# A change to a kernel

A Trainium2 kernel in raw Bass for eight cores. Each change is traced through the code before it is run; then its result is given, and at the end why.

## The inputs

From the reference program:

~~~python
D_MODEL = 1024
BATCH = 1
SEQ = 16384
DEPTH = 1
W_A = 3 * D_MODEL // 2
CONV_K = 3
CHUNK = 128
DH_B = 128
H_B = D_MODEL // DH_B
W_B = H_B * DH_B
D_FF = 4 * D_MODEL
N_PROJ = 3 * W_A + 2 * W_B + 2 * D_MODEL
LN_EPS = 1e-5
ALPHA = (2.0 * DEPTH) ** 0.25
BETA = (8.0 * DEPTH) ** -0.25
OFF_BA = 0
OFF_CA = OFF_BA + W_A
OFF_HA = OFF_CA + W_A
OFF_UB = OFF_HA + W_A
OFF_VB = OFF_UB + W_B
OFF_GA = OFF_VB + W_B
OFF_GB = OFF_GA + D_MODEL
kernel_name = "hybrid_shortconv_gmlp_deepnorm_encoder"
def setup_inputs(seed: int = 0) -> dict:
    key = jax.random.key(seed)
    ks = jax.random.split(key, 20)
    L = DEPTH
    def nrm(k, shape, scale):
        return jax.random.normal(k, shape, jnp.float32) * scale
    return {
        "x": nrm(ks[0], (BATCH, SEQ, D_MODEL), 1.0),
        "w_in": nrm(ks[1], (L, D_MODEL, N_PROJ), D_MODEL ** -0.5),
        "b_gate": nrm(ks[2], (L, 2 * D_MODEL), 0.02),
        "conv_w": nrm(ks[3], (L, CONV_K, W_A), CONV_K ** -0.5),
        "v_norm_g": 1.0 + nrm(ks[4], (L, W_B), 0.02),
        "v_norm_b": nrm(ks[5], (L, W_B), 0.02),
        "w_s": nrm(ks[6], (L, H_B, CHUNK, CHUNK), CHUNK ** -0.5),
        "b_s": 1.0 + nrm(ks[7], (L, H_B, CHUNK), 0.02),
        "w_pa": nrm(ks[8], (L, W_A, D_MODEL), W_A ** -0.5),
        "w_pb": nrm(ks[9], (L, W_B, D_MODEL), W_B ** -0.5),
        "w_o": nrm(ks[10], (L, D_MODEL, D_MODEL), BETA * D_MODEL ** -0.5),
        "ln1_g": 1.0 + nrm(ks[11], (L, D_MODEL), 0.02),
        "ln1_b": nrm(ks[12], (L, D_MODEL), 0.02),
        "w_ff1": nrm(ks[13], (L, D_MODEL, D_FF), BETA * D_MODEL ** -0.5),
        "w_ff2": nrm(ks[14], (L, D_FF, D_MODEL), BETA * D_FF ** -0.5),
        "ln2_g": 1.0 + nrm(ks[15], (L, D_MODEL), 0.02),
        "ln2_b": nrm(ks[16], (L, D_MODEL), 0.02),
    }
~~~

## The kernel

This version passes the check below. Parts that the changes do not touch are left out, as marked.

~~~python
import numpy as np
import concourse.bass as bass
import concourse.mybir as mybir
from concourse.bass_utils import run_bass_kernel_spmd
from contextlib import ExitStack
F32 = mybir.dt.float32
BF16 = mybir.dt.bfloat16
AF = mybir.ActivationFunctionType
ALU = mybir.AluOpType
NCORES = 8
D = 1024
SEQ = 16384
TOK = SEQ // NCORES
T = 1024
ST = TOK // T
# ... lines 16 to 20 left out
NS = 8
# ... lines 22 to 24 left out
N_WARM = 10
CV_CW0, CV_CW1, CV_CW2, CV_BGA, CV_BGB, CV_VG, CV_VB = 0, 12, 24, 36, 44, 52, 60
# ... lines 27 to 32 stand in the diff
        blocks.append((name, k0, nk, cols))
        return len(blocks) - 1
    p = {"A": [None] * 6, "U": [None] * 4, "YZ": [], "F1": [], "F2": []}
# ... lines 36 to 49 left out
    for g in range(4):
        c = ((g * 256, 256),)
        p["YZ"].append((
            add("w_pa", 0, 6, c),
            add("w_pa", 6, 6, c),
            add("w_in", 0, 8, ((OFF_GA + g * 256, 256),)),
            add("w_pb", 0, 8, c),
# ... lines 57 to 67 stand in the diff
def ab_no(st, ca, half):
    return (st * 12 + ca) * 2 + half
def y_no(st, oc, name, half):
    at = ("ya", "ga", "yb", "gb").index(name)
    return st * 64 + oc * 8 + (half * 4 + at if oc == 7 else at * 2 + half)
def gate_no(st, oc, name, half):
    at = ("ga", "gb").index(name)
    return st * 32 + oc * 4 + (half * 2 + at if oc == 7 else at * 2 + half)
def f1_no(st, fc, half):
    return st * 64 + (half * 16 + fc if fc < 16 else 32 + (fc - 16) * 2 + half)
V_SLOTS = {(5, 0): 0, (5, 2): 1, (6, 0): 2, (6, 1): 3, (6, 2): 4, (7, 0): 5, (7, 1): 6, (7, 2): 7}
V_AT = {tt: at for at, tt in V_SLOTS.items()}
def side_bank(st, at):
    ca, slot = at
# ... lines 82 to 85 left out
    if (ca, slot) in V_SLOTS:
# ... lines 87 to 94 left out
    for ca in range(0 if st else 4, 12):
# ... lines 96 to 101 left out
        for half in range(2):
# ... lines 103 to 107 left out
    for oc in range(8):
        for name, half in (Y_ORDER_END if oc == 7 else Y_ORDER):
# ... lines 110 to 113 left out
def f1_steps():
    for half in range(2):
        for fc in range(16):
            yield fc, half
# ... lines 118 to 125 stand in the diff
    "M3": ((0, 1, 1, False),),
    "M2": ((1, 0, 1, True), (1, 1, -1, True)),
# ... lines 128 to 133 left out
def into_done(st, m, t):
# ... lines 135 to 137 left out
    if st == ST - 1 and (m == "M7" or (m, t) == ("M1", 3)):
        n += 1
# ... lines 140 to 151 stand in the diff
O_HALO_BANKS = (2, 2, 1, 2)
SCALE_AT = {0: 1, 1: 2, 3: 3, 2: 4}
def block_uses():
    uses = {}
    for g, (lo, hi, b) in enumerate(W_PLAN["A"]):
        uses[lo] = uses[hi] = ("ch", g, 0)
        uses[b] = ("b", g, 0)
    for g, u in enumerate(W_PLAN["U"]):
        uses[u] = ("u", g, 0)
    for g, ids in enumerate(W_PLAN["YZ"]):
        for i, name in zip(ids, ("ya", "ya", "ga", "yb", "gb")):
            uses[i] = (name, g, 0)
# ... lines 164 to 171 stand in the diff
    nc = bass.Bass("TRN2", target_bir_lowering=False)
    x_d = nc.dram_tensor("x", [TOK, D], F32, kind="ExternalInput").ap()
    xh_d = nc.dram_tensor("xhT", [128, ST * 16], F32, kind="ExternalInput").ap()
    xT_d = nc.dram_tensor("xT", [ST * 1024, T], F32, kind="ExternalInput").ap()
# ... lines 176 to 182 stand in the diff
    bs_d = nc.dram_tensor("bsrow", [1, 1024], F32, kind="ExternalInput").ap()
    g2_d = nc.dram_tensor("ln2g", [1, 1024], F32, kind="ExternalInput").ap()
# ... lines 185 to 188 left out
    with ExitStack() as es:
        def sb(name, shape, dt):
            return es.enter_context(nc.sbuf_tensor(name, shape, dt))
        def sem(name):
            return es.enter_context(nc.semaphore(name))
        def sems(name, n):
            return [sem(f"{name}{i}") for i in range(n)]
        regP = sb("regP", [128, 32768], BF16)
        regQ = sb("regQ", [128, 8192], F32)
        regR = sb("regR", [128, 8, TW], BF16)
        ring = sb("ring", [128, NS, 2048], BF16)
        bigW = sb("bigW", [128, 8, 1024], BF16)
        t4 = [sb(f"t4_{i}", [128, 1032], F32) for i in range(5)]
        t2 = [sb(f"t2_{i}", [128, 512], F32) for i in range(4)]
# ... lines 203 to 209 stand in the diff
        hy = sb("hy", [128, 4, 4], F32)
# ... lines 211 to 213 left out
        st1 = [sb(f"st1_{i}", [128, 8], F32) for i in range(8)]
        st2 = [sb(f"st2_{i}", [128, 24], F32) for i in range(8)]
        junk2 = sb("junk2", [128, 8], F32)
        ps = es.enter_context(nc.psum_tensor("ps", [128, 8, 512], F32))
# ... lines 218 to 220 left out
        z_sb = regP[:, 20480:28672].rearrange("p (k n) -> p k n", k=8)
        hid = regP[:, 0:32768].rearrange("p (k n) -> p k n", k=32)
# ... lines 223 to 233 stand in the diff
        cvs = [rq[4 + (ca + 2) % 4] for ca in range(4)]
        par = [rq[i // 2][:, (i % 2) * 512:(i % 2 + 1) * 512] for i in range(8)]
        wsf, bsr = rq[6], rq[7]
        l_sw = sems("l_sw", 2)
        l_w0 = [sems("l_w0a", len(W_PIECES[0])), sems("l_w0b", len(W_PIECES[1]))]
        l_xT = sems("l_xT", 8)
        l_slot = sems("l_slot", NS)
        l_fslot = sems("l_fslot", NS)
        l_wide = sem("l_wide")
# ... lines 243 to 255 stand in the diff
        d_zero, d_cast, d_spill, d_col, d_halo = sem("d_zero"), sem("d_cast"), sem("d_spill"), sem("d_col"), sem("d_halo")
        d_ch, d_tap, d_a, d_cc, d_vst = sem("d_ch"), sem("d_tap"), sem("d_a"), sem("d_cc"), sem("d_vst")
        d_m, d_bb, d_gate, d_z = sem("d_m"), sem("d_bb"), sem("d_gate"), sem("d_z")
        d_o, d_var, d_mid, d_xbf, d_hid, d_aff = sem("d_o"), sem("d_var"), sem("d_mid"), sem("d_xbf"), sem("d_hid"), sem("d_aff")
        d_pre, d_x = sem("d_pre"), sem("d_x")
        d_f2, d_st2, d_agg, d_eps, d_rec, d_n1, d_n2 = sem("d_f2"), sem("d_st2"), sem("d_agg"), sem("d_eps"), sem("d_rec"), sem("d_n1"), sem("d_n2")
# ... lines 262 to 269 stand in the diff
            return ring[:, i % NS, 0:nk * ncol].rearrange("p (k n) -> p k n", k=nk)
        def freed(i):
# ... lines 272 to 280 left out
                return pe_u, st * 16 + 4 * g + 4
# ... lines 282 to 288 stand in the diff
            def _(e):
                def group(bank, pairs, done=None, n=512, o=0):
# ... lines 291 to 293 left out
                        i.then_inc(done, 1)
# ... lines 295 to 301 stand in the diff
                        j, half, kind = gi // 4, gi // 2 % 2, gi % 2
                        return e.matmul(ps[:, gi, :], lhsT=first[s][kc // 4][:, kc % 4, kind * 256 + j * 128:kind * 256 + (j + 1) * 128],
# ... lines 304 to 374 left out
                    for k in range(8):
                        ca, half, bank = k // 2, k % 2, O_BANKS[k]
# ... lines 377 to 400 left out
                def stage_a(st):
                    for kind, a, b in a_steps(st):
                        if kind == "third":
# ... lines 404 to 406 left out
                            ilo, ihi, _ = W_PLAN["A"][ca // 2]
                            lo, hi = block(st, ilo), block(st, ihi)
                            bank = 2 * (t % 2)
# ... lines 410 to 429 left out
                        elif kind == "b":
                            ca, half = a, b
                            ib = W_PLAN["A"][ca // 2][2]
                            W = block(st, ib)
# ... lines 434 to 440 left out
                        elif kind == "v":
                            tt = a
                            ts = slice(tt * 128, (tt + 1) * 128)
                            bank = side_bank(st, V_AT[tt])
# ... lines 445 to 468 left out
                        elif kind == "su":
# ... lines 470 to 472 left out
                            at = (8 + h // 2, h % 2 * 2 + half)
                            bank = side_bank(st, at)
# ... lines 475 to 492 left out
                def stage_y(st):
                    for oc, name, half in y_steps():
                        ids = W_PLAN["YZ"][oc // 2]
                        js = slice((oc % 2) * 128, (oc % 2 + 1) * 128)
                        hs = slice(half * 512, (half + 1) * 512)
                        bank = 2 * ("ya", "ga", "yb", "gb").index(name) + half
# ... lines 499 to 510 left out
                        elif name == "yb":
# ... lines 512 to 518 left out
                            W = block(st, ids[3])
                            group(bank, [(W[:, k, js], bb_sb[:, k, hs]) for k in range(8)], pe_y)
                        else:
# ... lines 522 to 530 left out
                            W = block(st, ig)
                            group(bank, [(W[:, k, js], xT[:, k, hs]) for k in range(8)], pe_y)
                def stage_o(st):
                    e.wait_ge(l_wide, 32 * st + 32)
                    for tt in range(8):
                        ts = slice(tt * 128, (tt + 1) * 128)
                        bank = 2 * (tt % 4)
# ... lines 538 to 549 left out
                def stage_f1(st):
                    for fc, half in f1_steps():
                        n = f1_no(0, fc, half)
                        ib = W_PLAN["F1"][fc // 2]
                        W = block(st, ib)
# ... lines 555 to 561 left out
                        else:
                            e.wait_ge(a_relu, st * 64 + n - 7)
                        group(n % 8, [(W[:, kc, (fc % 2) * 128:(fc % 2 + 1) * 128], x1T[:, kc, half * 512:(half + 1) * 512]) for kc in range(8)], pe_f1)
                def stage_f2(st):
                    for g, m in enumerate(F2_ORDER):
# ... lines 567 to 594 stand in the diff
                for st in range(ST):
# ... lines 596 to 601 left out
            def _(e):
# ... lines 603 to 697 left out
                def stage_y(st):
                    for oc, name, half in y_steps():
                        if name in ("ya", "yb"):
                            continue
                        at = ("ga", "gb").index(name)
                        bank = 2 + 4 * at + half
                        e.wait_ge(pe_y, y_no(st, oc, name, half) + 1)
                        if oc == 0:
                            e.wait_ge(d_bb, st * 16 + 16)
                        else:
                            e.wait_ge(d_z, st * 16 + (oc - 1) * 2 + half + 1)
                        e.activation(out=t2[2 * at + half][:], in_=ps[:, bank, :], func=AF.Sigmoid,
                                     bias=colv[:, (CV_BGA, CV_BGB)[at] + oc:(CV_BGA, CV_BGB)[at] + oc + 1]).then_inc(a_sig, 1)
                def stage_o(st):
                    for tt in range(8):
                        e.wait_ge(d_o, st * 8 + tt + 1)
                        e.activation(out=st1[tt][:, 1:2], in_=st1[tt][:, 0:1], func=AF.Copy, scale=-1.0 / D).then_inc(a_neg, 1)
                        e.wait_ge(a_neg, st * 8 + tt + 1)
                        e.activation(out=junk, in_=rq[tt], func=AF.Square, bias=st1[tt][:, 1:2], accum_out=st1[tt][:, 2:3]).then_inc(a_sq, 1)
                def stage_f1(st):
                    for fc, half in f1_steps():
                        n = f1_no(st, fc, half)
                        e.wait_ge(pe_f1, n + 1)
                        if n % 64 < 4:
                            e.wait_ge(d_z, st * 16 + 16)
                        else:
                            e.wait_ge(d_hid, n - 3)
                        e.activation(out=t2[n % 4][:], in_=ps[:, n % 8, :], func=AF.Relu).then_inc(a_relu, 1)
                opening()
                for st in range(ST):
# ... lines 728 to 730 left out
                    stage_f1(st)
# ... lines 732 to 738 stand in the diff
                            else:
# ... lines 740 to 742 left out
            def _(e):
                def taps(ca, hc, cv, n):
                    e.scalar_tensor_tensor(out=cv[:, 0:1024], in0=hc[:, 0:1024], scalar=colv[:, CV_CW0 + ca:CV_CW0 + ca + 1], in1=cv[:, 0:1024], op0=ALU.mult, op1=ALU.add).then_inc(d_tap, 1)
                    e.wait_ge(d_tap, 2 * n + 1)
                    e.scalar_tensor_tensor(out=cv[:, 0:1024], in0=hc[:, 2:1026], scalar=colv[:, CV_CW2 + ca:CV_CW2 + ca + 1], in1=cv[:, 0:1024], op0=ALU.mult, op1=ALU.add).then_inc(d_tap, 1)
# ... lines 748 to 797 left out
                def norm2(st, tt):
# ... lines 799 to 804 left out
                    e.scalar_tensor_tensor(out=rq[tt], in0=rq[tt], scalar=st2[tt][:, 18:19], in1=g2rep, op0=ALU.subtract, op1=ALU.mult).then_inc(d_n1, 1)
# ... lines 806 to 810 left out
                        e.wait_ge(p_ln2, n + 1)
# ... lines 812 to 827 stand in the diff
                            ca, i = a, b
# ... lines 829 to 833 left out
                            e.tensor_tensor(out=hc[:, o:o + THIRD], in0=ps[:, 2 * (t % 2) + 1, 0:THIRD], in1=hc[:, o:o + THIRD], op=ALU.mult).then_inc(d_ch, 1)
# ... lines 835 to 860 left out
                        elif kind == "su":
# ... lines 862 to 864 left out
                            bank = side_bank(st, (8 + h // 2, h % 2 * 2 + half))
# ... lines 866 to 868 left out
                            e.scalar_tensor_tensor(out=m[:].rearrange("p (c i) -> p c i", c=4), in0=ps[:, bank, :].rearrange("p (c i) -> p c i", c=4),
                                                   scalar=colv[:, CV_VG + h:CV_VG + h + 1], in1=Cc[:, h:h + 1, :].broadcast_to([128, 4, 128]),
                                                   op0=ALU.mult, op1=ALU.add).then_inc(d_m, 1)
                            e.wait_ge(d_m, n + 1)
                            e.wait_ge(a_gu, n + 1)
                            e.tensor_tensor(out=bb_sb[:, h, half * 512:(half + 1) * 512], in0=m[:], in1=gu[:], op=ALU.mult).then_inc(d_bb, 1)
                def stage_y(st):
                    for oc, name, half in y_steps():
                        if name in ("ya", "yb"):
                            continue
                        at = ("ga", "gb").index(name)
                        n = gate_no(st, oc, name, half)
# ... lines 881 to 891 stand in the diff
                        n = st * 8 + tt
                        if what == "mid":
# ... lines 894 to 896 left out
                            e.tensor_scalar(out=s1[:, 3:4], in0=s1[:, 2:3], scalar1=1.0 / D, scalar2=LN_EPS, op0=ALU.mult, op1=ALU.add).then_inc(d_var, 1)
                            e.scalar_tensor_tensor(out=rq[tt], in0=rq[tt], scalar=s1[:, 1:2], in1=g1[:, 0:1024], op0=ALU.add, op1=ALU.mult).then_inc(d_mid, 1)
                        else:
                            e.wait_ge(p_ln1, n + 1)
                            e.wait_ge(d_mid, n + 1)
# ... lines 902 to 908 stand in the diff
                def stage_o(st):
                    for tt in range(8):
                        ln1(st, O_EARLY[tt])
                        r3 = rq[tt].rearrange("p (a b) -> p a b", a=2)
                        bank = 2 * (tt % 4)
                        e.wait_ge(l_x[tt], 16 * st + 16)
                        e.wait_ge(pe_o, st * 8 + tt + 1)
                        e.scalar_tensor_tensor(out=r3, in0=r3, scalar=ALPHA, in1=ps[:, bank:bank + 2, :], op0=ALU.mult, op1=ALU.add, accum_out=st1[tt][:, 0:1]).then_inc(d_o, 1)
                def stage_f1(st):
                    for fc, half in f1_steps():
                        n = f1_no(st, fc, half)
                        e.wait_ge(a_relu, n + 1)
                        if (fc, half) == (31, 0):
                            e.wait_ge(a_sq, st * 8 + 8)
# ... lines 923 to 937 stand in the diff
                        for j, (rows, col, sign, first) in enumerate(F2_INTO[m]):
                            tt = 4 * rows + t
                            cs = slice(col * 512 + c, col * 512 + c + w)
                            if first:
                                e.wait_ge(d_aff, st * 8 + tt + 1)
# ... lines 943 to 946 left out
                            e.scalar_tensor_tensor(out=r, in0=r, scalar=ALPHA if first else 1.0, in1=p,
                                                   op0=ALU.mult, op1=ALU.add if sign > 0 else ALU.subtract).then_inc(d_f2, 1)
# ... lines 949 to 1017 left out
            def _(e):
                def load_first(s, c):
# ... lines 1020 to 1022 left out
                    e.dma_start(out=ring[:, 3 * s + k0 // 4, o:o + n * 512], in_=w0_d[r0:r0 + n * 128, :].rearrange("(p k) n -> p (k n)", k=n)).then_inc(l_w0[s][c], 16)
                def load_xT(st, kc):
# ... lines 1025 to 1043 stand in the diff
                                     ("w", 1, 4), ("w", 1, 5)):
                        if kind == "w":
# ... lines 1046 to 1053 left out
                    for s in range(2):
                        for n, gi in enumerate(g for g in (O_FIRST, O_SECOND)[s] if g % 2):
                            j, half = gi // 4, gi // 2 % 2
                            c = hcs[2 * s + j][:, 1 + half * 512:513 + half * 512]
                            e.wait_ge(d_col, 8 * s + (O_FIRST, O_SECOND)[s].index(gi) + 1)
                            e.tensor_tensor(out=c, in0=c, in1=par[4 * s + 2 * j + half], op=ALU.mult).then_inc(p_mul, 1)
                    load_block(0 + NS)
                    load_wide(0)
                    e.dma_start(out=wsTb[:], in_=wsT_d.rearrange("p (h i) -> p h i", h=8)).then_inc(l_ws, 16)
                    load_block(1 + NS)
# ... lines 1064 to 1069 stand in the diff
                    for kind, a, b in a_steps(st):
                        if kind == "third" and a % 2 and b == 2:
                            load_block(o + W_PLAN["A"][a // 2][0])
                            load_block(o + W_PLAN["A"][a // 2][1])
# ... lines 1074 to 1083 stand in the diff
                            s = stat[tt]
                            e.wait_ge(d_vst, n + 3)
                            e.tensor_scalar(out=s[:, 14:15], in0=s[:, 13:14], scalar1=LN_EPS, scalar2=1.0, op0=ALU.add, op1=ALU.mult).then_inc(p_v, 1)
# ... lines 1087 to 1089 left out
                            e.tensor_scalar(out=s[:, 21:22], in0=s[:, 12:13], scalar1=s[:, 15:16], scalar2=-1.0, op0=ALU.mult, op1=ALU.mult).then_inc(p_v, 1)
# ... lines 1091 to 1095 left out
                def stage_y(st):
                    o = st * NBLK + NS
                    for oc, name, half in y_steps():
                        if oc % 2 and half:
                            pa0, pa1, ga, pb, gb = W_PLAN["YZ"][oc // 2]
                            if name == "ya":
                                load_block(o + pa0)
# ... lines 1103 to 1111 stand in the diff
                            s1 = st1[tt]
                            e.wait_ge(d_var, st * 8 + tt + 1)
# ... lines 1114 to 1117 left out
                def stage_f1(st):
                    o = st * NBLK + NS
                    for fc, half in f1_steps():
# ... lines 1121 to 1138 stand in the diff
                            load_block((st + 1) * NBLK + b)
                        for tt in range(4):
# ... lines 1141 to 1143 left out
                    else:
                        for n, tt in enumerate(END_POOL):
# ... lines 1146 to 1148 left out
                            e.tensor_scalar(out=s2[:, 22:23], in0=s2[:, 18:19], scalar1=s2[:, 21:22], scalar2=-1.0, op0=ALU.mult, op1=ALU.mult).then_inc(p_m, 1)
# ... lines 1150 to 1161 left out
            def _(e):
# ... lines 1163 to 1169 left out
                e.wait_ge(pe_b, 8)
                e.wait_ge(d_a, 4)
# ... lines 1172 to 1181 stand in the diff
                            e.wait_ge(d_n2, agg_no(st - 1, a) + 1)
# ... lines 1183 to 1185 left out
                        elif kind == "su" and (a, b) == (0, 1):
                            for tt in range(8):
                                e.wait_ge(a_vn, st * 8 + tt + 1)
                                e.dma_start(out=rq[tt], in_=x_d[st * T + tt * 128:st * T + (tt + 1) * 128, :]).then_inc(l_x[tt], 16)
# ... lines 1190 to 1193 left out
                        e.wait_ge(d_cast, 2)
# ... lines 1195 to 1211 stand in the diff
                            e.dma_start(out=ring[:, i % NS, :], in_=sc_d[r0:r0 + 128, :]).then_inc(l_fslot[i % NS], 16)
                    if st + 1 < ST:
# ... lines 1214 to 1216 left out
                    else:
                        for tt in (4, 5, 6, 7, 0, 1, 2):
                            if tt in END_POOL:
                                e.wait_ge(p_y, END_POOL.index(tt) + 1)
# ... lines 1221 to 1242 left out
    ], axis=1)
# ... lines 1244 to 1253 left out
        for st in range(ST):
# ... lines 1255 to 1257 left out
        per_core.append((xc, np.concatenate(rows, axis=0), np.ascontiguousarray(np.concatenate(halos, axis=1))))
    return cvs, wsT, bsrow, per_core
def _block_layout(mats):
    wblk = np.zeros((NWB, 128, 2048), np.float32)
    for i, (name, k0, nk, cols) in enumerate(W_BLOCKS[:NWB]):
        rows = mats[name][k0 * 128:(k0 + nk) * 128]
        sub = np.concatenate([rows[:, c:c + n] for c, n in cols], axis=1)
        flat = sub.reshape(nk, 128, -1).transpose(1, 0, 2).reshape(128, -1)
# ... lines 1266 to 1272 stand in the diff
           ln1_g, ln1_b, w_ff1, w_ff2, ln2_g, ln2_b):
    f = lambda a: np.ascontiguousarray(np.asarray(a, dtype=np.float32))
# ... lines 1275 to 1298 left out
~~~

## The check

Each version is built for the chip and then run in the instruction-level simulator with its race detector on. The run must end, and the outputs must be finite and agree with the reference within bounds. A version can fail by a data race, a semaphore race, a deadlock, NaN or inf, wrong values, a read of memory that it has not written, or a refusal by the build. The simulator fills memory that was never written with NaN and refuses most reads of bytes that still belong to an earlier tile. The race detector takes semaphore waits and drains, with what follows from them, as order. Queue order serves between TensorE's matmuls and transposes, except in the row-tile case below; on another engine it does not order a compute instruction's write after an earlier compute instruction's read, whatever the distance. It also counts as data races, when nothing orders them, two engines on one PSUM bank and 32-partition quadrant, reads included; two matmuls from different row tiles of one tiling mode into one bank and quadrant; and two Pool instructions in which different Q7 cores both read or both write the same 16 partitions, the cores being counted from each operand's start partition. A wait on an engine's compute instruction covers its earlier compute instructions. Most reads of SBUF or PSUM bytes last written under another tensor's name are refused, padding included.

## Change 1, to the kernel above

~~~diff
--- before.py
+++ after.py
@@ -27,6 +27,10 @@
 NCV = 84
 PIECES = tuple((k, 1) for k in range(8))
 W_PIECES = (tuple((k, 1) for k in range(8)), ((0, 1), (1, 1), (2, 1), (3, 1), (4, 2), (6, 2)))
+F2_ORDER = ("M5", "M3", "M2", "M6", "M4", "M1", "M7")
+F2_PLAIN = {"M2": 0, "M5": 1}
+F2_PLACE = {"M3": 0, "M4": 1, "M1": 2, "M6": 3, "M7": 4}
+F2_BY_CHUNK = ("M5", "M3", "M2", "M6", "M4")
 def weight_blocks():
     blocks = []
     def add(name, k0, nk, cols):
@@ -57,11 +61,12 @@
             add("w_in", 0, 8, ((OFF_GB + g * 256, 256),)),
         ))
     p["F1"] = [add("w_ff1", 0, 8, ((g * 256, 256),)) for g in range(16)]
-    p["F2"] = [[add("scratch", q * 4, 4, ((0, 512),)) for q in range(4)] for _ in range(7)]
+    p["F2"] = [[add("w2q" if m in F2_PLAIN else "scratch", q * 4, 4, ((0, 512),)) for q in range(4)] for m in F2_ORDER]
     return blocks, p
 W_BLOCKS, W_PLAN = weight_blocks()
 NBLK = len(W_BLOCKS)
 NWB = W_PLAN["F2"][0][0]
+BY_SP = [name == "scratch" for name, _, _, _ in W_BLOCKS]
 OPENED = (0, 1, 3, 4)
 def third_no(st, ca, i):
     return (24 if st else 0) + (ca - (0 if st else 4)) * 3 + i
@@ -118,8 +123,6 @@
     for fc in range(16, 32):
         for half in range(2):
             yield fc, half
-F2_ORDER = ("M5", "M3", "M2", "M6", "M4", "M1", "M7")
-F2_PLACE = {"M2": 0, "M3": 1, "M4": 2, "M5": 3, "M1": 4, "M6": 5, "M7": 6}
 F2_BANK = {"M5": 0, "M3": 4, "M2": 0, "M6": 4, "M4": 0, "M1": 4, "M7": 4}
 F2_INTO = {
     "M5": ((0, 1, 1, True), (0, 0, -1, True)),
@@ -140,12 +143,20 @@
     return n + (t + 1) * len(F2_INTO[m])
 def m_no(st, m, t):
     return st * 28 + F2_ORDER.index(m) * 4 + t
-PRE_A = {ca: ca - 4 for ca in range(4, 12)}
-PRE_Y = {oc: 8 + oc for oc in range(8)}
+PRE_A = {5: 0, 7: 1, 9: 2, 11: 3}
+PRE_Y = {1: 4, 2: 5, 3: 6, 4: 7, 5: 8, 6: 9}
+PRE_F = {9: 10, 17: 11, 25: 12, 33: 13, 41: 14, 49: 15}
+N_EARLY = 10
+def pre_buffer(k):
+    if k % 2:
+        return 1, k // 2
+    return (0, k // 2) if k < N_EARLY else (2, (k - N_EARLY) // 2)
+AFF_AT = {12 + 3 * tt: tt for tt in range(8)}
 def agg_no(st, tt):
     return st * 8 + (tt - 4 if tt >= 4 else tt + 4)
-END_DVE = (4, 5, 1, 2, 3)
-END_POOL = (6, 7, 0)
+END_DVE = (5, 7, 1, 2, 3)
+END_POOL = (4, 6, 0)
+END_ACT = (4, 5, 6, 7, 1, 0, 2, 3)
 O_FIRST = (2, 3, 0, 1, 4, 5, 6, 7)
 O_SECOND = (2, 3, 4, 5, 6, 7, 0, 1)
 O_BANKS = (3, 4, 5, 0, 3, 4, 6, 7)
@@ -164,8 +175,8 @@
     for g, i in enumerate(W_PLAN["F1"]):
         uses[i] = ("f1", g, 0)
     for n, ids in enumerate(W_PLAN["F2"]):
-        for i in ids:
-            uses[i] = ("f2", n, 0)
+        for q, i in enumerate(ids):
+            uses[i] = ("f2", n, q)
     return uses
 USES = block_uses()
 def build_program():
@@ -176,7 +187,7 @@
     w0_d = nc.dram_tensor("wfirst", [2 * 1024, 512], F32, kind="ExternalInput").ap()
     wb_d = nc.dram_tensor("wblk", [NWB * 128, 2048], F32, kind="ExternalInput").ap()
     w2_d = nc.dram_tensor("w2q", [16 * 128, 2048], F32, kind="ExternalInput").ap()
-    sc_d = nc.dram_tensor("scratch", [7 * 4 * 128, 2048], BF16, kind="Internal").ap()
+    sc_d = nc.dram_tensor("scratch", [5 * 4 * 128, 2048], BF16, kind="Internal").ap()
     wg_d = nc.dram_tensor("wbig", [2 * 128, 8192], F32, kind="ExternalInput").ap()
     cv_d = nc.dram_tensor("colvecs", [128, NCV], F32, kind="ExternalInput").ap()
     wsT_d = nc.dram_tensor("wsT", [128, 1024], F32, kind="ExternalInput").ap()
@@ -203,7 +214,6 @@
         Cc = sb("Cc", [128, 8, 128], F32)
         rep2 = sb("rep2", [128, 2048], F32)
         g2rep, b2rep = rep2[:, 0:1024], rep2[:, 1024:2048]
-        raw = [rep2[:, i * 1024:(i + 1) * 1024].bitcast(BF16).rearrange("p (s n) -> p s n", s=4) for i in range(2)]
         wsTb = sb("wsTb", [128, 8, 128], BF16)
         ones = sb("ones", [128, 128], F32)
         xhf = sb("xhf", [128, ST * 16], F32)
@@ -223,11 +233,15 @@
         xT = regR
         x1T = regR
         xs = bigW[:].rearrange("p k (a n) -> p (k a) n", a=2)
-        sc_by_part = sc_d.rearrange("(m q p) n -> p m q n", m=7, q=4)
+        sc_by_part = sc_d.rearrange("(m q p) n -> p m q n", m=5, q=4)
         rq = [regQ[:, i * 1024:(i + 1) * 1024] for i in range(8)]
         xbt = [regP[:, 28672 + i * 1024:28672 + (i + 1) * 1024] for i in range(3)]
         junk = regP[:, 31744:32768]
-        summed = regP[:, 28672:30208].rearrange("p (s n) -> p s n", s=3)
+        in_regP = regP[:, 28672:32256].rearrange("p (s n) -> p s n", s=7)
+        in_rep2 = rep2[:, 0:1792].bitcast(BF16).rearrange("p (s n) -> p s n", s=7)
+        raw = [in_regP[:, 0:4], in_rep2[:, 0:4], t4[0][:, 0:1024].bitcast(BF16).rearrange("p (s n) -> p s n", s=4)]
+        summed = [in_regP[:, 4:7], in_rep2[:, 4:7], t4[1][:, 0:768].bitcast(BF16).rearrange("p (s n) -> p s n", s=3)]
+        w2_by_part = w2_d.rearrange("(q c p) (s n) -> q p c s n", q=4, c=4, s=4)
         g1, b1 = t4[4], t4[2]
         sw = t4[4]
         hcs = t4[0:4]
@@ -243,13 +257,13 @@
         l_ws, l_xh, l_cv = sem("l_ws"), sem("l_xh"), sem("l_cv")
         l_wsf, l_bsr = sem("l_wsf"), sem("l_bsr")
         l_g1, l_b1, l_g2, l_b2 = sem("l_g1"), sem("l_b1"), sem("l_g2"), sem("l_b2")
-        l_raw, l_sc = sems("l_raw", 2), sem("l_sc")
+        l_raw, l_sc = sems("l_raw", 3), sems("l_sc", 3)
         l_x = sems("l_x", 8)
         l_x1T = sems("l_x1T", 8)
         l_y = sems("l_y", 8)
         pe_o1, pe_o2, pe_o3, pe_o4, pe_oh = sem("pe_o1"), sem("pe_o2"), sem("pe_o3"), sem("pe_o4"), sem("pe_oh")
         pe_ch, pe_b, pe_v, pe_s, pe_u, pe_cc = sem("pe_ch"), sem("pe_b"), sem("pe_v"), sem("pe_s"), sem("pe_u"), sem("pe_cc")
-        pe_y, pe_o, pe_f1, pe_f2 = sem("pe_y"), sem("pe_o"), sem("pe_f1"), sem("pe_f2")
+        pe_y, pe_o, pe_f1, pe_f2, pe_fq = sem("pe_y"), sem("pe_o"), sem("pe_f1"), sem("pe_f2"), sem("pe_fq")
         a_cast, a_xh, a_spill, a_scale, a_edge, a_hy = sem("a_cast"), sem("a_xh"), sem("a_spill"), sem("a_scale"), sem("a_edge"), sem("a_hy")
         a_c, a_gv, a_vn, a_gu, a_sig = sem("a_c"), sem("a_gv"), sem("a_vn"), sem("a_gu"), sem("a_sig")
         a_neg, a_sq, a_relu, a_root, a_u = sem("a_neg"), sem("a_sq"), sem("a_relu"), sem("a_root"), sem("a_u")
@@ -262,8 +276,7 @@
         p_mem, p_mul, p_v, p_ln1, p_ln2 = sem("p_mem"), sem("p_mul"), sem("p_v"), sem("p_ln1"), sem("p_ln2")
         p_m, p_g, p_y = sem("p_m"), sem("p_g"), sem("p_y")
         def landed(i):
-            of_f2 = i % NBLK >= NWB
-            return 16 * sum(1 for j in range(i % NS, i + 1, NS) if j not in OPENED and (j % NBLK >= NWB) == of_f2)
+            return 16 * sum(1 for j in range(i % NS, i + 1, NS) if j not in OPENED and BY_SP[j % NBLK] == BY_SP[i % NBLK])
         def block(st, b):
             i = st * NBLK + b
             nk, ncol = W_BLOCKS[b][2], sum(n for _, n in W_BLOCKS[b][3])
@@ -282,7 +295,7 @@
             if what == "f1":
                 return pe_f1, f1_no(st, 2 * g + 1, 1) + 1
             if what == "f2":
-                return pe_f2, m_no(st, F2_ORDER[g], 3) + 1
+                return (pe_f2, m_no(st, F2_ORDER[g], 3) + 1) if q == 3 else (pe_fq, (st * 7 + g) * 3 + q + 1)
             return pe_y, y_no(st, 2 * g + 1, what, 1) + 1
         with nc.Block() as block_:
             @block_.tensor
@@ -295,7 +308,7 @@
                 def slot_ready(st, b):
                     i = st * NBLK + b
                     if i not in OPENED:
-                        e.wait_ge((l_fslot if b >= NWB else l_slot)[i % NS], landed(i))
+                        e.wait_ge((l_fslot if BY_SP[b] else l_slot)[i % NS], landed(i))
                 def opening():
                     first = [[ring[:, 3 * s + i, :].rearrange("p (k n) -> p k n", k=4) for i in range(2)] for s in range(2)]
                     def part(s, gi, kc, start, stop):
@@ -567,28 +580,49 @@
                         left = {"M5": xs, "M3": hid[:, 0:16, 0:512], "M2": xs, "M6": hid[:, 0:16, 512:1024],
                                 "M4": hid[:, 16:32, 512:1024], "M1": hid[:, 0:16, 0:512], "M7": hid[:, 16:32, 0:512]}[m]
                         onto = m in ("M6", "M7")
-                        for t in range(4):
-                            bank = F2_BANK[m] + t
+                        def operands_ready(q):
+                            slot_ready(st, W_PLAN["F2"][g][q])
+                            if m in ("M5", "M2", "M6"):
+                                e.wait_ge(d_x, st * 20 + {"M5": 0, "M2": 4, "M6": 8}[m] + q + 1)
+                            elif q == 0 and m == "M3":
+                                e.wait_ge(d_hid, st * 64 + 64)
+                            elif q == 0 and m in ("M1", "M7"):
+                                e.wait_ge(d_x, st * 20 + {"M7": 16, "M1": 20}[m])
+                        def bank_ready(t):
                             if m in ("M5", "M3"):
-                                e.wait_ge(a_relu, st * 64 + 56 + bank + 1)
+                                e.wait_ge(a_relu, st * 64 + 56 + F2_BANK[m] + t + 1)
                             else:
                                 e.wait_ge(d_f2, into_done(st, {"M2": "M5", "M6": "M3", "M4": "M2", "M1": "M6", "M7": "M1"}[m], t))
-                            if t == 0 and m in ("M3", "M4"):
-                                e.wait_ge(d_hid, st * 64 + 64)
-                            if t == 0 and m in ("M1", "M7"):
-                                e.wait_ge(d_x, st * 20 + {"M7": 16, "M1": 20}[m])
-                            split = st == ST - 1 and m in ("M1", "M7") and t == 3
+                        def product(q, t, k, bank, c=0, n=512):
+                            W = block(st, W_PLAN["F2"][g][q])
+                            return e.matmul(ps[:, bank, 0:n], lhsT=left[:, 4 * q + k, t * 128:(t + 1) * 128], rhs=W[:, k, c:c + n],
+                                            start=q == 0 and k == 0 and not onto, stop=q == 3 and k == 3, skip_group_check=onto)
+                        if m in F2_BY_CHUNK:
+                            for q in range(4):
+                                operands_ready(q)
+                                for t in range(4):
+                                    if q == 0:
+                                        bank_ready(t)
+                                    for k in range(4):
+                                        i = product(q, t, k, F2_BANK[m] + t)
+                                    if q == 3:
+                                        i.then_inc(pe_f2, 1)
+                                if q < 3:
+                                    i.then_inc(pe_fq, 1)
+                            continue
+                        for t in range(4):
+                            bank_ready(t)
+                            split = st == ST - 1 and t == 3
                             if split and m == "M1":
                                 e.wait_ge(d_f2, into_done(st, "M4", 3))
-                            for c, n, bank in ((0, 256, 3), (256, 256, 7)) if split else ((0, 512, bank),):
-                                for k in range(16):
-                                    if t == 0 and k % 4 == 0:
-                                        slot_ready(st, W_PLAN["F2"][g][k // 4])
-                                        if m in ("M5", "M2", "M6"):
-                                            e.wait_ge(d_x, st * 20 + {"M5": 0, "M2": 4, "M6": 8}[m] + k // 4 + 1)
-                                    W = block(st, W_PLAN["F2"][g][k // 4])
-                                    i = e.matmul(ps[:, bank, 0:n], lhsT=left[:, k, t * 128:(t + 1) * 128], rhs=W[:, k % 4, c:c + n],
-                                                 start=k == 0 and not onto, stop=k == 15, skip_group_check=onto)
+                            for c, n, bank in ((0, 256, 3), (256, 256, 7)) if split else ((0, 512, F2_BANK[m] + t),):
+                                for q in range(4):
+                                    if t == 0:
+                                        operands_ready(q)
+                                    for k in range(4):
+                                        i = product(q, t, k, bank, c, n)
+                                    if t == 3 and q < 3 and (c or not split):
+                                        i.then_inc(pe_fq, 1)
                                 if m == "M7" or not split or c:
                                     i.then_inc(pe_f2, 1)
                 opening()
@@ -732,7 +766,7 @@
                     if st + 1 < ST:
                         place_halo(st + 1)
                     else:
-                        for tt in (4, 5, 6, 7, 0, 1, 2, 3):
+                        for tt in END_ACT:
                             if tt in END_POOL:
                                 e.wait_ge(p_m, END_POOL.index(tt) + 1)
                                 e.activation(out=rq[tt], in_=rq[tt], func=AF.Identity, scale=st2[tt][:, 21:22], bias=st2[tt][:, 22:23]).then_inc(a_u, 1)
@@ -812,16 +846,14 @@
                     e.wait_ge(d_n1, n + 1)
                     e.scalar_tensor_tensor(out=rq[tt], in0=rq[tt], scalar=st2[tt][:, 21:22], in1=b2rep, op0=ALU.mult, op1=ALU.add).then_inc(d_n2, 1)
                 def form_operands(k):
-                    b = raw[k % 2]
-                    e.wait_ge(l_raw[k % 2], 16 * (k // 2) + 16)
-                    if k:
-                        e.wait_ge(l_sc, 32 * k)
-                    e.tensor_tensor(out=summed[:, 0, :], in0=b[:, 0, :], in1=b[:, 3, :], op=ALU.add).then_inc(d_pre, 1)
-                    e.tensor_tensor(out=summed[:, 1, :], in0=b[:, 0, :], in1=b[:, 1, :], op=ALU.add).then_inc(d_pre, 1)
-                    e.tensor_tensor(out=summed[:, 2, :], in0=b[:, 2, :], in1=b[:, 3, :], op=ALU.add).then_inc(d_pre, 1)
-                    e.wait_ge(d_pre, 5 * k + 3)
-                    e.tensor_tensor(out=b[:, 1, :], in0=b[:, 1, :], in1=b[:, 3, :], op=ALU.subtract).then_inc(d_pre, 1)
-                    e.tensor_tensor(out=b[:, 2, :], in0=b[:, 2, :], in1=b[:, 0, :], op=ALU.subtract).then_inc(d_pre, 1)
+                    at, earlier = pre_buffer(k)
+                    b, c = raw[at], summed[at]
+                    e.wait_ge(l_raw[at], 16 * earlier + 16)
+                    e.tensor_tensor(out=c[:, 0, :], in0=b[:, 0, :], in1=b[:, 1, :], op=ALU.add).then_inc(d_pre, 1)
+                    e.tensor_tensor(out=c[:, 1:3, :], in0=b[:, 0:2, :], in1=b[:, 2:4, :], op=ALU.add).then_inc(d_pre, 1)
+                    e.wait_ge(d_pre, 4 * k + 2)
+                    e.tensor_tensor(out=b[:, 2, :], in0=b[:, 2, :], in1=b[:, 1, :], op=ALU.subtract).then_inc(d_pre, 1)
+                    e.tensor_tensor(out=b[:, 3, :], in0=b[:, 3, :], in1=b[:, 0, :], op=ALU.subtract).then_inc(d_pre, 1)
                 def stage_a(st):
                     for kind, a, b in a_steps(st):
                         if kind == "third":
@@ -881,11 +913,11 @@
                         t = t2[2 * at + half]
                         e.wait_ge(a_sig, n + 1)
                         e.tensor_tensor(out=t[:], in0=ps[:, 4 * at + half, :], in1=t[:], op=ALU.mult).then_inc(d_gate, 1)
+                        if st == 0 and (name, half) == ("ga", 1) and oc in PRE_Y:
+                            form_operands(PRE_Y[oc])
                         if name == "gb":
                             e.wait_ge(d_gate, n + 1)
                             e.tensor_tensor(out=z_sb[:, oc, half * 512:(half + 1) * 512], in0=t2[half][:], in1=t2[2 + half][:], op=ALU.add).then_inc(d_z, 1)
-                            if st == 0 and half:
-                                form_operands(PRE_Y[oc])
                 def ln1(st, ops):
                     for what, tt in ops:
                         s1 = st1[tt]
@@ -902,7 +934,7 @@
                             if n % 8 == 0:
                                 e.wait_ge(l_b1, 16 * st + 16)
                             if n == 0:
-                                e.wait_ge(l_sc, 32 * 16)
+                                e.wait_ge(l_sc[0], 32 * 5)
                             if tt >= 3:
                                 e.wait_ge(l_x1T[tt - 3], 16 * st + 16)
                             e.scalar_tensor_tensor(out=xbt[tt % 3], in0=rq[tt], scalar=s1[:, 4:5], in1=b1[:, 0:1024], op0=ALU.mult, op1=ALU.add).then_inc(d_xbf, 1)
@@ -923,15 +955,18 @@
                         r = t2[n % 4]
                         e.tensor_tensor(out=hid[:, fc, half * 512:(half + 1) * 512], in0=r[:], in1=r[:], op=ALU.mult).then_inc(d_hid, 1)
                         ln1(st, O_LATE.get(n % 64, ()))
+                        if st == 0 and n in PRE_F:
+                            form_operands(PRE_F[n])
+                        if n % 64 in AFF_AT:
+                            tt = AFF_AT[n % 64]
+                            e.wait_ge(d_xbf, st * 8 + tt + 1)
+                            e.scalar_tensor_tensor(out=rq[tt], in0=rq[tt], scalar=st1[tt][:, 4:5], in1=b1[:, 0:1024], op0=ALU.mult, op1=ALU.add).then_inc(d_aff, 1)
                         if half == 0 and fc in (19, 23, 27, 31):
                             k = fc - 19
                             e.wait_ge(d_hid, n + 1)
                             e.wait_ge(pe_o, st * 8 + 8)
                             e.tensor_tensor(out=xs[:, k:k + 4, :], in0=hid[:, k:k + 4, 0:512], in1=hid[:, 16 + k:20 + k, 0:512], op=ALU.add).then_inc(d_x, 1)
                 def stage_f2(st):
-                    for tt in range(8):
-                        e.wait_ge(d_xbf, st * 8 + tt + 1)
-                        e.scalar_tensor_tensor(out=rq[tt], in0=rq[tt], scalar=st1[tt][:, 4:5], in1=b1[:, 0:1024], op0=ALU.mult, op1=ALU.add).then_inc(d_aff, 1)
                     ending = st == ST - 1
                     def into(m, t, c=0, w=512, more=0):
                         e.wait_ge(pe_f2, m_no(st, m, t) + 1 + (more if m == "M7" else 0))
@@ -1025,19 +1060,29 @@
                     r0 = st * 1024 + kc * 128
                     e.dma_start(out=xT[:, kc, 0:T], in_=xT_d[r0:r0 + 128, :]).then_inc(l_xT[kc], 16)
                 def load_block(i):
-                    if i >= ST * NBLK or i % NBLK >= NWB:
+                    if i >= ST * NBLK or BY_SP[i % NBLK]:
                         return
                     nk, ncol = W_BLOCKS[i % NBLK][2], sum(n for _, n in W_BLOCKS[i % NBLK][3])
                     b = i % NBLK
                     if i >= NS:
                         e.wait_ge(*freed(i - NS))
-                    e.dma_start(out=ring[:, i % NS, 0:nk * ncol], in_=wb_d[b * 128:(b + 1) * 128, 0:nk * ncol]).then_inc(l_slot[i % NS], 16)
+                    if W_BLOCKS[b][0] == "w2q":
+                        _, g, q = USES[b]
+                        source = w2_by_part[q][:, :, F2_PLAIN[F2_ORDER[g]], :]
+                        e.dma_start(out=ring[:, i % NS, :].rearrange("p (c n) -> p c n", c=4), in_=source).then_inc(l_slot[i % NS], 16)
+                    else:
+                        e.dma_start(out=ring[:, i % NS, 0:nk * ncol], in_=wb_d[b * 128:(b + 1) * 128, 0:nk * ncol]).then_inc(l_slot[i % NS], 16)
                 def load_wide(k):
                     e.dma_start(out=bigW[:].rearrange("p k n -> p (k n)"), in_=wg_d[k * 128:(k + 1) * 128, :]).then_inc(l_wide, 16)
                 def load_raw(k):
-                    if k >= 2:
-                        e.wait_ge(l_sc, 32 * (k - 1))
-                    e.dma_start(out=raw[k % 2], in_=w2_d[k * 128:(k + 1) * 128, :].rearrange("p (s n) -> p s n", s=4)).then_inc(l_raw[k % 2], 16)
+                    if k > 15:
+                        return
+                    at, earlier = pre_buffer(k)
+                    if earlier:
+                        e.wait_ge(l_sc[at], 32 * earlier)
+                    elif at == 2:
+                        e.wait_ge(d_a, ab_no(0, 11, 1) + 1)
+                    e.dma_start(out=raw[at], in_=w2_d[k * 128:(k + 1) * 128, :].rearrange("p (s n) -> p s n", s=4)).then_inc(l_raw[at], 16)
                 def opening():
                     for kind, *a in (("x", 0), ("x", 1), ("w", 1, 0), ("w", 1, 1), ("x", 2), ("w", 1, 2), ("x", 3), ("w", 1, 3),
                                      ("w", 0, 2), ("w", 0, 3), ("x", 4), ("w", 0, 4), ("x", 5), ("w", 0, 5), ("x", 6), ("w", 0, 6), ("x", 7), ("w", 0, 7),
@@ -1064,6 +1109,7 @@
                     for i in (2, 3, 4, 5):
                         load_block(i + NS)
                     load_raw(0)
+                    load_raw(1)
                     e.wait_ge(p_mem, 3)
                 def stage_a(st):
                     o = st * NBLK + NS
@@ -1074,10 +1120,11 @@
                         elif kind == "b" and b == 1:
                             if a % 2:
                                 load_block(o + W_PLAN["A"][a // 2][2])
-                            if st == 0 and a + 1 in PRE_A:
-                                load_raw(PRE_A[a + 1])
-                            elif st == 0 and a == 11:
-                                load_raw(PRE_Y[0])
+                            if st and a == 0:
+                                e.wait_ge(pe_f2, m_no(st - 1, "M2", 3) + 1)
+                                load_wide(0)
+                            if st == 0 and PRE_A.get(a, 0):
+                                load_raw(PRE_A[a] + 1)
                         elif kind == "v":
                             tt = a
                             n = 3 * (st * 8 + tt)
@@ -1103,9 +1150,8 @@
                                 load_block(o + pa1)
                             else:
                                 load_block(o + {"ga": ga, "yb": pb, "gb": gb}[name])
-                        if st == 0 and name == "gb" and half:
-                            if oc < 7:
-                                load_raw(PRE_Y[oc + 1])
+                        if st == 0 and (name, half) == ("ga", 1) and oc in PRE_Y:
+                            load_raw(PRE_Y[oc] + 1)
                 def root1(st, ops):
                     for what, tt in ops:
                         if what == "mid":
@@ -1121,18 +1167,20 @@
                         root1(st, O_LATE.get(f1_no(0, fc, half), ()))
                         if fc % 2 and half:
                             load_block(o + W_PLAN["F1"][fc // 2])
+                        if st == 0 and f1_no(0, fc, half) in PRE_F:
+                            load_raw(PRE_F[f1_no(0, fc, half)] + 1)
                 def stage_f2(st):
                     o = st * NBLK + NS
                     if st + 1 < ST:
                         e.wait_ge(pe_f1, st * 64 + 64)
                         for kc in range(8):
                             load_xT(st + 1, kc)
+                    for b in W_PLAN["F2"][F2_ORDER.index("M2")]:
+                        load_block(st * NBLK + b)
                     def root2(tt, n):
                         e.wait_ge(d_eps, n + 1)
                         e.tensor_tensor(out=st2[tt][:, 21:22], in0=st2[tt][:, 20:21], in1=chalf[:, 0:1], op=ALU.pow).then_inc(p_ln2, 1)
                     if st + 1 < ST:
-                        e.wait_ge(pe_f2, m_no(st, "M2", 3) + 1)
-                        load_wide(0)
                         for tt in range(4, 8):
                             root2(tt, agg_no(st, tt))
                         for b in range(4):
@@ -1172,10 +1220,11 @@
                 e.dma_start(out=wsf, in_=wsT_d).then_inc(l_wsf, 16)
                 e.dma_start(out=bsr, in_=bs_d.broadcast_to([128, 1024])).then_inc(l_bsr, 16)
                 def store_operands(k):
-                    e.wait_ge(d_pre, 5 * k + 5)
-                    at = slice(k % 4 * 512, k % 4 * 512 + 512)
-                    e.dma_start(out=sc_by_part[:, 0:4, k // 4, at], in_=raw[k % 2]).then_inc(l_sc, 16)
-                    e.dma_start(out=sc_by_part[:, 4:7, k // 4, at], in_=summed[:]).then_inc(l_sc, 16)
+                    at, _ = pre_buffer(k)
+                    cols = slice(k % 4 * 512, k % 4 * 512 + 512)
+                    e.wait_ge(d_pre, 4 * k + 4)
+                    e.dma_start(out=sc_by_part[:, 0:2, k // 4, cols], in_=raw[at][:, 2:4]).then_inc(l_sc[at], 16)
+                    e.dma_start(out=sc_by_part[:, 2:5, k // 4, cols], in_=summed[at]).then_inc(l_sc[at], 16)
                 for st in range(ST):
                     for kind, a, b in a_steps(st):
                         if kind == "tail":
@@ -1195,17 +1244,20 @@
                     e.dma_start(out=g1[:, 0:1024], in_=g1_d.broadcast_to([128, 1024])).then_inc(l_g1, 16)
                     e.wait_ge(d_a, ab_no(st, 10, 1) + 1)
                     e.dma_start(out=b1[:, 0:1024], in_=b1_d.broadcast_to([128, 1024])).then_inc(l_b1, 16)
-                    for oc in range(8) if st == 0 else ():
-                        store_operands(PRE_Y[oc])
+                    for k in PRE_Y.values() if st == 0 else ():
+                        store_operands(k)
                     for tt in range(8):
                         e.wait_ge(d_xbf, st * 8 + tt + 1)
                         e.dma_start(out=x1T[:, :, tt * 128:(tt + 1) * 128], in_=xbt[tt % 3], transpose=True).then_inc(l_x1T[tt], 16)
                     if st == 0:
-                        e.wait_ge(l_sc, 32 * 16)
+                        for k in PRE_F.values():
+                            store_operands(k)
+                        for at, sets in enumerate((5, 8, 3)):
+                            e.wait_ge(l_sc[at], 32 * sets)
                         e.dma_start(out=g2rep, in_=g2_d.broadcast_to([128, 1024])).then_inc(l_g2, 16)
                         e.dma_start(out=b2rep, in_=b2_d.broadcast_to([128, 1024])).then_inc(l_b2, 16)
                     for g, m in enumerate(F2_ORDER):
-                        for q in range(4):
+                        for q in range(4) if m in F2_PLACE else ():
                             i = st * NBLK + W_PLAN["F2"][g][q]
                             r0 = (F2_PLACE[m] * 4 + q) * 128
                             e.wait_ge(*freed(i - NS))
@@ -1266,7 +1318,8 @@
         wblk[i, :, 0:flat.shape[1]] = flat
     return wblk.reshape(NWB * 128, 2048)
 def _quarters(w):
-    return np.ascontiguousarray(w.reshape(2, 16, 128, 2, 512).transpose(1, 2, 0, 3, 4)).reshape(16 * 128, 2048)
+    q = w.reshape(2, 16, 128, 2, 512)
+    return np.stack([q[0, :, :, 0], q[1, :, :, 1], q[0, :, :, 1], q[1, :, :, 0]], axis=2).reshape(16 * 128, 2048)
 def _wide_layout(w):
     return w.reshape(8, 128, 1024).transpose(1, 0, 2).reshape(128, 8192)
 def kernel(x, w_in, b_gate, conv_w, v_norm_g, v_norm_b, w_s, b_s, w_pa, w_pb, w_o,
~~~

### Trace

1. Hunks in order.
- Constants: `F2_ORDER` moves up; `F2_PLAIN`, `F2_BY_CHUNK` and `BY_SP` are new; `F2_PLACE` is renumbered to five entries. M2 and M5 blocks become "w2q".
- `PRE_A`/`PRE_Y`/`PRE_F`, `pre_buffer`, `AFF_AT` and the END tuples set a new schedule.
- `uses` carries q; `scratch` shrinks to 5·4·128 rows.
- `raw`, `summed`: three sets, in regP, rep2 and t4[0]/t4[1]. `l_raw` and `l_sc` become lists of three; `pe_fq` is new.
- `landed`, `freed`, `slot_ready` follow `BY_SP`. PE stage_f2 goes by chunk for five products.
- ACT: end order. DVE: `form_operands`, its places, and the aff ops inside stage_f1.
- Pool: w2q loads, `load_raw`, `load_wide(0)` moved to stage_a. SP: stores, waits, scratch loads. `_quarters`: slot order.

2. Algebra. `_quarters` gives slots 00, 11, 01, 10 (K half, column half). c0 = 00+11; `c[:, 1:3] = b[:, 0:2] + b[:, 2:4]` gives 00+01 and 11+10; b2 = 01−11; b3 = 10−00. The store puts b2, b3, c0, c1, c2 at places 0 to 4. Before, place 1 (M3) was 01−11, 2 (M4) 10−00, 4 (M1) 00+11, 5 (M6) 00+01, 6 (M7) 10+11. The new `F2_PLACE` (M3 0, M4 1, M1 2, M6 3, M7 4) agrees. M2 was 00 and M5 was 11; `F2_PLAIN` 0 and 1 agree with the new slots. The values are right.

3. `d_pre` counts: two increments, then `wait_ge(d_pre, 4 * k + 2)`, then two more; k=0 waits 2, k=15 waits 62, and the store waits 4k+4. All sixteen k go in order 0 to 3, 4 to 9, 10 to 15. Consistent.

4. `pre_buffer`: k=0,2,4,6,8 give buffer 0 with earlier 0 to 4; odd k=1 to 15 give buffer 1 with earlier 0 to 7; k=10,12,14 give buffer 2 with earlier 0 to 2. Set counts 5, 8, 3 match `enumerate((5, 8, 3))`. Is buffer reuse ordered? `load_raw(k)` waits `l_sc[at] >= 32 * earlier`, both stores of every earlier set, and DVE waits `l_raw[at]` of that load before writing `summed[at]`. For k=4: l_sc[0] ≥ 64 covers k=0 and 2. That closes raw and summed against their own stores.

5. Weight ring. During F1, `load_block(o + F1)` reaches eight blocks ahead: the last eight F1 blocks pull in M5's four on Pool, while M3's four return because `BY_SP` is true, and SP loads those. Pool's M2 loads wait `freed(i - 8)`, which is M5's q: `pe_fq` q+1 for q<3, `pe_f2` for q=3. PE increments `pe_fq` three times per product in both branches; for the split M1, only when c is 256, the last use. Counts (st*7+g)*3+q+1 hold. No cycle appears: M5 needs nothing that waits on M2.

6. `load_wide(0)` at stage_a of st=1, a=0, waits `pe_f2` for M2's last tile. xs lives in bigW and is read only by M5 and M2, both done by then. This closes.

7. Buffer 0 lies in regP: `in_regP = regP[:, 28672:32256]`, seven slots of 512. raw[0] is 28672:30720 and summed[0] is 30720:32256. Neighbours in regP: `xbt` covers 28672:31744, and `junk = regP[:, 31744:32768]`. So summed[0] slot 2, at 31744:32256, is the first half of junk. The old summed ended at 30208 and did not touch junk. Who writes junk, and is that after the last store from buffer 0?

8. The last user of buffer 0 is k=8. `PRE_Y[5]` = 8, so DVE forms it at oc=5, after ("ga", 1). SP waits d_pre ≥ 36 and issues `sc_by_part[:, 2:5, ...] <- summed[at]`, reading 30720:32256. Its completion is the step of l_sc[0] from 128 to 160.

9. The junk writer is ACT in stage_o: for tt=0 it waits `d_o >= 1`, then a_neg, and runs `e.activation(out=junk, in_=rq[tt], func=AF.Square, ...)`. Between this write and the k=8 store's read some wait that shows the store complete must stand, such as one on l_sc[0] ≥ 160. Because l_sc was one semaphore and is now a list, an unchanged line that waits on it could not be valid, so the printed lines hold every wait:
- Pool `load_raw`: l_sc[0] at most 32·4 = 128 (k=8); it never asks for the fifth set. `load_raw(10)` goes to buffer 2 and waits only `d_a`.
- DVE in ln1: `if n == 0: e.wait_ge(l_sc[0], 32 * 5)`.
- SP before g2rep: after all the transposes.

10. Does the DVE wait come before d_o = 1? It sits in the else branch for tt=0, behind `e.wait_ge(d_mid, n + 1)`, so after tt=0's "mid". Mid uses st1[0] columns 1 and 2; column 2 is the accumulator of ACT's Square for tt=0, the very junk write in question. Thus the wait guards xbt but follows the first junk write. O_EARLY is left out, but no placing of that else branch for tt=0 can come before its own Square with valid data.

11. Other chains into d_o = 1: DVE waits `l_x[0]` and `pe_o`. The x loads were issued by SP in stage_a, before the store of k=8. PE's stage_o waits `l_wide`, a Pool load, and products of z; no hop passes through the completion of k=8's store. DVE's form of k=9 waits l_raw[1], whose Pool load waited l_sc[1] ≥ 128, the stores of k=1, 3, 5, 7. Those are other DMAs; the Trainium skill's DMA page says that completion is not first-in first-out per issuing engine, and k=8's store is issued later than k=7's anyway. The d_pre order covers DVE's write of summed, not SP's later read of it.

12. So the DMA read of regP 31744:32256 and ACT's Square write of the same bytes have nothing between them. Time separates them (oc=6, oc=7 and stage_o's first matmuls), so values would probably survive, but the detector does not take time as order.

13. Remaining places. Buffer 2 in t4[0], t4[1]: the load waits `d_a` 24, DVE's last conv product of st 0; b1 and g1 are t4[2] and t4[4], so disjoint. rep2 holds g2 only after SP has waited on all three sets. The AFF ops need d_xbf of their own engine, placed by O_EARLY and O_LATE, which are left out. The END tuples feed partly unprinted waits, so they are not judged.

14. Forecast: the earliest fault met is the overlap of summed[0] with junk, at the first Square of stage_o in st=0, present on every schedule as an unordered pair. Values, counts and ring order trace clean, so a data race is expected.

Verdict before the run: it fails with a data race (chance of passing: 7 in 100).

### Result

The version failed with a data race.

~~~text
RaceCondition: Single-core race (core 0)
WRITE(regP) without proper synchronization with prior op READ(regP) that updates l_sc0 to 160, but this WRITE only waited on l_sc0 >= 128. The prior op is SDMA packets on HWDGE queue of SP (qSPDynamicHW) engines 0,1,2,3,4,5,6,7,8,9,10,11,12,13,14,15 (#33 on engine 0).
Prior Instruction I-10145 :  SP DMACopy out=[dt.bfloat16@scratch_set+2621440:[[2048, 128], [1048576, 3], [1, 512]]] in=[dt.bfloat16@regP_set+30720:[[32768, 128], [512, 3], [1, 512]]] queue=qSPDynamicHW mode=Copy oob_is_err=True cce_op=AluOpType.bypass single_packet=False ant_dge_precooked=True  update:S[l_sc0]+=16
Current Instruction I-6813 : ACT Activation out=[dt.bfloat16@regP_set+31744:[[32768, 128], [1, 1024]], dt.float32@st1_0_set+2:[[8, 128], [1, 1]]] in=[dt.float32@regQ_set:[[8192, 128], [1, 1024]], dt.float32@st1_0_set+1:[[8, 128], [1, 1]], 1, 0] func=ActivationFunctionType.Square  update:S[a_sq]++1
~~~

## Trying a fix

Steps 7 to 11 found it: the read at `regP_set+30720` is k=8's store of `summed[0]`, and ACT's Square writes `junk` at 31744 knowing only `l_sc0` >= 128, not 160. ACT must wait for 160 before its first Square; seven slots do not fit below `junk`.

~~~diff
--- before.py
+++ after.py
@@ -748,4 +748,6 @@
                         e.activation(out=st1[tt][:, 1:2], in_=st1[tt][:, 0:1], func=AF.Copy, scale=-1.0 / D).then_inc(a_neg, 1)
                         e.wait_ge(a_neg, st * 8 + tt + 1)
+                        if st == 0 and tt == 0:
+                            e.wait_ge(l_sc[0], 32 * 5)
                         e.activation(out=junk, in_=rq[tt], func=AF.Square, bias=st1[tt][:, 1:2], accum_out=st1[tt][:, 2:3]).then_inc(a_sq, 1)
                 def stage_f1(st):
~~~

The count of 160 is all five sets of buffer 0, so the store's read ends before the first Square, and later Squares follow on ACT. DVE forms k=8 at oc=5, before `stage_o`, and SP's store does not depend on a Square, so no cycle appears. What remains is a fault the first one hid, in the left-out `O_LATE` placing, the uses of `t4`, or the new end order. The printed counts there agree, so a pass is likelier. Chance of passing: 83 in 100.

The patched version passed the check.

The passing run confirms that a count of 160 ahead of the first Square orders the two accesses to `junk`; the patched version was not run on a chip. The patch cures the fault with one wait, and no part of the change is given up. ACT need not take the wait itself, as "ACT must wait for 160" has it: the same wait on DVE ahead of its first `d_o` would reach ACT through `e.wait_ge(d_o, st * 8 + tt + 1)`. That form was not run. The END tuples were run only together with the rest.

## Why change 1 failed

The deciding rule is the check's: only waits and drains, with what follows from them, order a DMA's read and another engine's write, and the Trainium skill's DMA page agrees, since only a completion semaphore at its full count shows that a DMA is done. Before the change `summed` ended at 30208, clear of `junk`, and `raw` lay in `rep2`. A chip has the same hole: a late store would put Square values into `scratch`. Timing may hide it.

The trace in hindsight. Steps 7 to 11 decided it: the overlap, then the search for a wait on 160 ahead of the first Square. These steps hold, except for one count in step 8.

Step 8 is false in "Its completion is the step of l_sc[0] from 128 to 160": each store adds 16, so the two k=8 stores together add 32, and this one supplies 16 of them. Step 1 is false in one detail: `freed` does not follow `BY_SP`; its changed line turns on `q`.

Step 10 notes that `O_EARLY` is left out and holds without it, since "mid" reads the Square's sum. Step 13 leaves the END tuples and `O_LATE` unjudged; the patched version's pass settles them for the simulator.

To carry over. When a staging buffer is moved or enlarged inside a shared region, compare its new column range with every other view of that region. Each later compute writer of shared columns, scratch outputs such as `junk` included, must be ordered after the buffer's last SP DMA by a wait at a full count, of its own or one that reaches it through other waits.
